# A change to a kernel

A Trainium2 kernel in Tile for eight cores. Each change is traced through the code before it is run; then its result is given, and at the end why.

## The inputs

From the reference program:

~~~python
D_MODEL = 1024
BATCH = 1
SEQ = 512
DEPTH = 1
MEM_LEN = 256
N_BRANCH = 3
MIX_W = D_MODEL // 2
CONV_K = 3
SB_HEADS = 8
SB_HEAD_DIM = MIX_W // SB_HEADS
SB_BLOCK = 128
RET_HEADS = 4
RET_HEAD_DIM = MIX_W // RET_HEADS
RET_CHUNK = 128
XA_HEADS = 4
XA_HEAD_DIM = D_MODEL // XA_HEADS
D_FF = 4 * D_MODEL
ROPE_BASE = 10000.0
EPS = 1e-6
SPLIT_POINTS = tuple(MIX_W * i for i in range(1, 11))
IN_COLS = 10 * MIX_W + N_BRANCH * D_MODEL
kernel_name = "hybrid_gated_conv_stickbreak_retention_block"
_drawn_inputs = setup_float32
def setup_float32(seed: int = 0) -> dict:
    key = jax.random.key(0)
    ks = jax.random.split(key, 20)
    f32 = jnp.float32
    def nrm(k, shape, scale):
        return jax.random.normal(k, shape, f32) * scale
    return {
        "x": nrm(ks[0], (BATCH, SEQ, D_MODEL), 1.0),
        "mem": nrm(ks[1], (BATCH, MEM_LEN, D_MODEL), 1.0),
        "norm_mix_g": 1.0 + nrm(ks[2], (DEPTH, D_MODEL), 0.02),
        "w_in": nrm(ks[3], (DEPTH, D_MODEL, IN_COLS), D_MODEL ** -0.5),
        "b_gate": nrm(ks[4], (DEPTH, N_BRANCH, D_MODEL), 0.02),
        "conv_w": nrm(ks[5], (DEPTH, CONV_K, MIX_W), CONV_K ** -0.5),
        "conv_b": nrm(ks[6], (DEPTH, MIX_W), 0.02),
        "ret_norm_g": 1.0 + nrm(ks[7], (DEPTH, MIX_W), 0.02),
        "w_branch": nrm(ks[8], (DEPTH, N_BRANCH, MIX_W, D_MODEL), MIX_W ** -0.5),
        "w_o": nrm(ks[9], (DEPTH, D_MODEL, D_MODEL), D_MODEL ** -0.5),
        "norm_xa_g": 1.0 + nrm(ks[10], (DEPTH, D_MODEL), 0.02),
        "norm_mem_g": 1.0 + nrm(ks[11], (DEPTH, D_MODEL), 0.02),
        "w_xq": nrm(ks[12], (DEPTH, D_MODEL, D_MODEL), D_MODEL ** -0.5),
        "w_xkv": nrm(ks[13], (DEPTH, D_MODEL, 2 * D_MODEL), D_MODEL ** -0.5),
        "w_xo": nrm(ks[14], (DEPTH, D_MODEL, D_MODEL), D_MODEL ** -0.5),
        "norm_mlp_g": 1.0 + nrm(ks[15], (DEPTH, D_MODEL), 0.02),
        "w_up": nrm(ks[16], (DEPTH, D_MODEL, D_FF), D_MODEL ** -0.5),
        "w_down": nrm(ks[17], (DEPTH, D_FF, D_MODEL), D_FF ** -0.5),
        "final_g": 1.0 + nrm(ks[18], (D_MODEL,), 0.02),
    }
def setup_float32(seed=0):
    import zlib
    import numpy as np
    out = dict(_drawn_inputs(seed))
    spreads = {}
    factors = {'b_gate': 8.0,
     'conv_b': 5.815,
     'ret_norm_g': 8.0,
     'norm_xa_g': 8.0,
     'norm_mem_g': 8.0,
     'norm_mlp_g': 9.959,
     'final_g': 8.51}
    for name, (base, spread) in spreads.items():
        noise = np.random.default_rng([zlib.crc32(name.encode()), seed]).standard_normal(out[name].shape)
        drawn = base * np.exp(spread * noise) if base else spread * noise
        out[name] = __import__('jax').numpy.asarray(drawn.astype(out[name].dtype))
    for name, factor in factors.items():
        out[name] = (out[name] * factor).astype(out[name].dtype)
    return out
def setup_inputs():
    return {k: jnp.asarray(v).astype(jnp.bfloat16) for k, v in setup_float32(0).items()}
~~~

## The kernel

This version passes the check below. Lines that stand in the diff are not repeated here, as marked.

~~~python
import math
import numpy as np
import ml_dtypes
import concourse.bass as bass
from concourse import mybir
BF = mybir.dt.bfloat16
FH = mybir.dt.float16
F32 = mybir.dt.float32
AF = mybir.ActivationFunctionType
ALU = mybir.AluOpType
AX = mybir.AxisListType
G8 = [list(range(8))]
EPS = 1e-6
bf16 = ml_dtypes.bfloat16
def input_shard_spec():
    c = ("core_a", "core_b", "hbm")
    return {"w_up": (None, None, c), "w_down": (None, c, None)}
def _consts():
    ident = np.eye(128)
    rot = np.zeros((128, 128))
    for d in range(64):
        rot[d + 64, d] = -1.0
        rot[d, d + 64] = 1.0
    sel = np.zeros((128, 64))
    for d in range(64):
        sel[64 + d, d] = 1.0
    r = np.arange(128)
    negl = np.where(r[:, None] >= r[None, :], -1.0, 0.0)
    neg1 = -np.ones((128, 128))
    one = np.ones((128, 128))
    strict = np.where(r[:, None] < r[None, :], 1.0, 0.0)
    negbig = np.where(r[:, None] < r[None, :], 0.0, -1e30)
    cols = np.concatenate([ident, rot, sel, negl, neg1, one, strict, negbig], axis=1)
    pos = np.arange(512, dtype=np.float64)
    inv = 10000.0 ** (-np.arange(0, 128, 2, dtype=np.float64) / 128)
    ang = pos[:, None] * inv[None, :]
    cos = np.concatenate([np.cos(ang).T, np.cos(ang).T], 0)
    sin = np.concatenate([np.sin(ang).T, np.sin(ang).T], 0)
    rel = np.arange(512)[None, :] - r[:, None]
    dec = []
    for h in range(4):
        lg = math.log1p(-(2.0 ** (-5.0 - h)))
        dec.append(np.where(rel >= 0, np.exp(np.maximum(rel, 0) * lg), 0.0) * 128 ** -0.5)
    return cols.astype(bf16), np.concatenate([cos, sin], 1).astype(np.float16), np.stack(dec).astype(np.float32)
def kernel(tc, ins, outs):
    nc = tc.nc
    out = outs[0]
    mm = nc.tensor.matmul
    pid = nc.sync.partition_id()
    hd = nc.sync.snap(pid // 2)
    gpid = nc.gpsimd.partition_id()
    ghd = nc.gpsimd.snap(gpid // 2)
    nc.scalar.preload_act_table_set("natural_log_exp_and_others")
    cols_np, tabs_np, dec_np = _consts()
    cdram = nc.inline_tensor(cols_np, name="ctab")
# ... lines 56 to 72 stand in the diff
        xts = [T(f"xt{q}", [128, 2, 1024], BF) for q in range(2)]
        xr = ins["x"][0].rearrange("(i p) d -> p i d", p=128)
        ct = T("ct", [128, cols_np.shape[1]], BF)
        vrg = T("vrg", [8, 128], BF)
        for i in range(4):
            dma(out=xts[i // 2][:, i % 2, :], in_=xr[:, i, :])
        nc.scalar.dma_start(out=vrg[:], in_=ins["norm_mix_g"].rearrange("o (k p) -> (o k) p", p=128))
        nc.scalar.dma_start(out=ct[:, 0:128], in_=cdram[:, 0:128])
        o = 0
        cdict = {}
        for nme, w in [("ident", 128), ("rot", 128), ("sel", 64), ("negl", 128), ("neg1", 128), ("one", 128), ("strict", 128), ("negbig", 128)]:
            cdict[nme] = ct[:, o:o + w]
            o += w
        ident, rot, sel, negl, neg1, one, strict, negbig = [cdict[k] for k in ("ident", "rot", "sel", "negl", "neg1", "one", "strict", "negbig")]
        vrow = T("vrow", [48, 128], BF)
        nc.gpsimd.memset(vrow[:], 0.0)
        vd = nc.gpsimd.dma_start
        for n, nm in enumerate(["norm_mem_g", "norm_xa_g", "norm_mlp_g"]):
            vd(out=vrow[8 * n + 8:8 * n + 16, :], in_=ins[nm].rearrange("o (k p) -> (o k) p", p=128))
        vd(out=vrow[32:40, :], in_=ins["final_g"].rearrange("(k p) -> k p", p=128))
        vd(out=vrow[40:43, :], in_=ins["b_gate"][0].rearrange("n (t p) -> (n t) p", p=128)[bass.ds(gpid * 3, 3), :])
# ... lines 94 to 99 stand in the diff
        wrk = T("wrk", [128, 8, 128], BF)
        wrg = T("wrg", [128, 8, 128], BF)
        wv = T("wv", [128, 8, 192], BF)
        wsqk = T("wsqk", [128, 8, 128], BF)
        wcch = T("wcch", [128, 8, 128], BF)
        wcb = T("wcb", [128, 8, 64], BF)
        tab = T("tab", [128, 2, 512])
        dec = T("dec", [128, 512], F32)
        dma(out=wsqk[:, :, 0:64], in_=wr[:, :, bass.ds(pid * 64 + 512 * 3, 64)])
        dma(out=wsqk[:, :, 64:128], in_=wr[:, :, bass.ds(pid * 64 + 512 * 4, 64)])
        dma(out=wv[:, :, 64:192], in_=wr[:, :, bass.ds(hd * 128 + 512 * 8, 128)])
        dma(out=wv[:, :, 0:64], in_=wr[:, :, bass.ds(pid * 64 + 512 * 5, 64)])
        dma(out=ct[:, 128:], in_=cdram[:, 128:])
        dma(out=wrq[:], in_=wr[:, :, bass.ds(hd * 128 + 512 * 6, 128)])
        dma(out=wrk[:], in_=wr[:, :, bass.ds(hd * 128 + 512 * 7, 128)])
        dma(out=tab[:].rearrange("p a b -> p (a b)"), in_=tdram[:, :])
        dma(out=dec[:], in_=ddram[bass.ds(hd, 1), :, :].rearrange("o p f -> (o p) f"))
        dma(out=wrg[:], in_=wr[:, :, bass.ds(hd * 128 + 512 * 9, 128)])
        dma(out=wg[:], in_=wr[:, :, bass.ds(pid * 384 + 5120, 384)])
        dma(out=wcch[:, :, 0:64], in_=wr[:, :, bass.ds(pid * 64 + 512, 64)])
        dma(out=wcch[:, :, 64:128], in_=wr[:, :, bass.ds(pid * 64 + 1024, 64)])
        dma(out=wcb[:], in_=wr[:, :, bass.ds(pid * 64, 64)])
        mt = T("mt", [128, 2, 1024], BF)
        dma(out=mt[:], in_=ins["mem"][0].rearrange("(i p) d -> p i d", p=128))
        wkv = T("wkv", [128, 8, 2, 128], BF)
        kvr = ins["w_xkv"][0].rearrange("(k p) f -> p k f", p=128)
        dma(out=wkv[:, :, 0, :], in_=kvr[:, :, bass.ds(pid * 128, 128)])
        dma(out=wkv[:, :, 1, :], in_=kvr[:, :, bass.ds(pid * 128 + 1024, 128)])
        xo = T("xo", [64, 1024], BF)
        dma(out=xo[:], in_=ins["x"][0][bass.ds(pid * 64, 64), :])
        wb01 = T("wb01", [128, 8, 1024], BF)
        wbr = ins["w_branch"][0]
        dma(out=wb01[0:64, :, :], in_=wbr[0].rearrange("(r p) d -> p r d", p=64))
        dma(out=wb01[64:128, :, :], in_=wbr[1].rearrange("(r p) d -> p r d", p=64))
        wb2 = T("wb2", [128, 4, 1024], BF)
        dma(out=wb2[:], in_=wbr[2].rearrange("(r p) d -> p r d", p=128))
        wo = T("wo", [128, 8, 1024], BF)
        wxq = T("wxq", [128, 8, 1024], BF)
        for w, nm in [(wo, "w_o"), (wxq, "w_xq")]:
# ... lines 139 to 147 stand in the diff
        nc.tensor.transpose(gps_[:, 0:8], vrg[:], ident[0:8, 0:8])
        g_mix = T("gmix", [128, 8], F32)
        nc.vector.tensor_copy(g_mix[:], gps_[:, 0:8])
        qsc = T("qsc", [128, 1], F32)
        nc.vector.memset(qsc[0:64, :], 0.125)
        nc.vector.memset(qsc[64:128, :], 1.0)
        epst = T("epst", [128, 1], F32)
        nc.vector.memset(epst[:], EPS)
        def norm_rows(src, nt, g, dst, name):
            ss = T(name + "ss", [128, nt], F32)
            rs = T(name + "rs", [128, nt], F32)
            dgs = [T(f"{name}dg{i}", [128, 128]) for i in range(nt)]
            for i in range(nt):
                jk = wk.tile([128, 512], BF, name="sqj")
                jk2 = wk.tile([128, 512], BF, name="sqj2", bufs=1)
                nc.scalar.activation(jk[:], src[i][:, 0:512], AF.Square, accum_out=ss[:, i:i + 1])
                nc.vector.scalar_tensor_tensor(jk2[:], src[i][:, 512:1024], 1.0, src[i][:, 512:1024], ALU.mult, ALU.mult, accum_out=rs[:, i:i + 1])
                nc.vector.tensor_tensor(rs[:, i:i + 1], rs[:, i:i + 1], ss[:, i:i + 1], ALU.add)
                nc.scalar.activation(rs[:, i:i + 1], rs[:, i:i + 1], AF.Ln, scale=1.0 / 1024, bias=epst[:])
                nc.scalar.activation(rs[:, i:i + 1], rs[:, i:i + 1], AF.Exp, scale=-0.5)
                nc.vector.tensor_scalar(dgs[i][:], ident, rs[:, i:i + 1], None, ALU.mult)
            for k in range(8):
                tp = PS()
                for i in range(nt):
                    mm(tp[:, 128 * i:128 * i + 128], lhsT=src[i][:, 128 * k:128 * k + 128], rhs=dgs[i][:], start=True, stop=True)
                if k % 2 == 0:
# ... lines 174 to 181 stand in the diff
            for k in range(8):
                mm(ps, lhsT=w[:, k, :], rhs=hT[k], start=k == 0, stop=k == 7)
            return ps
        def sigm(dst, src, bias, name):
            y = wk.tile([128, 8, 64], F32, name=name)
            nc.vector.tensor_scalar(y[:], src, bias, -30.0, ALU.add, ALU.max)
            nc.scalar.activation(y[:], y[:], AF.Exp, scale=-1.0)
            nc.scalar.activation(y[:], y[:], AF.Ln, bias=1.0)
            nc.scalar.activation(dst, y[:], AF.Exp, scale=-1.0)
        qkp = proj(wsqk)
        qk = T("qk", [128, 512])
        nc.scalar.activation(qk[:], qkp, AF.Copy, scale=qsc[:])
# ... lines 194 to 211 stand in the diff
            b_ = wk.tile([128, 512], FH, name="rb")
            nc.scalar.activation(b_[:], p_, AF.Copy)
            rp = PS()
            mm(rp[:], lhsT=rot, rhs=b_[:], start=True, stop=True)
# ... lines 216 to 258 stand in the diff
            s_ = PS()
            mm(s_[:, 0:W], lhsT=qr[1][:, 128 * j:128 * j + 128], rhs=qr[0][:, 128 * j:512], start=True, stop=True)
# ... lines 261 to 271 stand in the diff
        sg = T("sg", [128, 512])
        nc.vector.scalar_tensor_tensor(sg[:], rgp, vec[:, 43:44], sig[:], ALU.mult, ALU.mult)
        osq = T("osq", [128, 512], BF)
        nc.scalar.activation(osq[:], oret[:], AF.Square)
        varp = PS()
        mm(varp[:], lhsT=one, rhs=osq[:], start=True, stop=True)
        rsd = T("rsd", [128, 512], F32)
        nc.scalar.activation(rsd[:], varp[:], AF.Ln, scale=1.0 / 128, bias=epst[:])
# ... lines 280 to 299 stand in the diff
            for t in range(3):
                mm(gps[t][:], lhsT=wg[:, k, 128 * t:128 * t + 128], rhs=hT[k], start=k == 0, stop=k == 7)
        for t in range(3):
            sigm(gs[:, :, t, :], gps[t][:].rearrange("p (s r) -> p s r", s=8), vec[:, 40 + t:41 + t], "ge")
        gall = T("gall", [128, 8, 192])
        with tc.collective(replica_groups=G8, shared_outs=[gall[:]], sems=1, stream="a") as cc:
            n = cc.remote_dma_broadcast_einops(gall[:], gs[:].rearrange("p s t r -> p s (t r)"), remote_sem=cc.sems[0], rearrange="R p S f -> S p R f")
            cc.wait_inc(cc.sems[0], n, acquire=[gall[:]])
        ball = [T(f"ball{q}", [128, 8, 64]) for q in range(2)]
        with tc.collective(replica_groups=G8, shared_outs=[b_[:] for b_ in ball], sems=2, stream="b") as cc:
            for q, b_ in enumerate([br, brr]):
                n = cc.remote_dma_broadcast_einops(ball[q][:], b_[:], remote_sem=cc.sems[q], rearrange="R p S f -> S p R f")
            for q in range(2):
                cc.wait_inc(cc.sems[q], n, acquire=[ball[q][:]])
        mT = T("mT", [128, 8, 256])
        norm_rows([mt[:, i, :] for i in range(2)], 2, g_mem, [mT[:, k, :] for k in range(8)], "m")
        kvm = T("kvm", [128, 512])
        kp = PS()
        for k in range(8):
            mm(kp[:, 0:256], lhsT=wkv[:, k, 0, :], rhs=mT[:, k, :], start=k == 0, stop=k == 7)
        vp2 = PS()
        for i in range(2):
            for k in range(8):
                mm(vp2[:, 128 * i:128 * i + 128], lhsT=mT[:, k, 128 * i:128 * i + 128], rhs=wkv[:, k, 1, :], start=k == 0, stop=k == 7)
        nc.scalar.activation(kvm[:, 0:256], kp[:, 0:256], AF.Copy)
        nc.vector.tensor_copy(kvm[:, 256:512], vp2[:, 0:256])
        kv = T("kv", [128, 8, 512])
        with tc.collective(replica_groups=G8, shared_outs=[kv[:]], sems=1, stream="c") as cc:
            n = cc.remote_dma_broadcast_einops(kv[:], kvm[:], remote_sem=cc.sems[0], repeat="R p f -> S p R f")
            cc.wait_inc(cc.sems[0], n, acquire=[kv[:]])
        xoT = T("xoT", [128, 8, 64], BF)
        xp = PS(BF)
# ... lines 332 to 477 stand in the diff
~~~

## The check

Each version is built for the chip and then run in the instruction-level simulator with its race detector on. The run must end, and the outputs must be finite and agree with the reference within bounds. A version can fail by a data race, a semaphore race, a deadlock, NaN or inf, wrong values, a read of memory that it has not written, or a refusal by the build. The simulator fills memory that was never written with NaN and refuses most reads of bytes that still belong to an earlier tile. Tile gives a tile its slot at its first write; tiles of one tag take their slots in the order in which the code first writes them, while other ready work may be reordered; a deadlock over slots is found when the kernel is built.

## Change 1, to the kernel above

~~~diff
--- before.py
+++ after.py
@@ -56,17 +56,17 @@
     tdram = nc.inline_tensor(tabs_np, name="rtab")
     ddram = nc.inline_tensor(dec_np, name="dtab")
     sbuf = tc.sbuf_pool(name="sb", bufs=1)
-    psum = tc.psum_pool(name="ps", bufs=8)
+    psum = tc.psum_pool(name="ps", bufs=7)
+    psumj = tc.psum_pool(name="psj", bufs=1)
     wkp = tc.sbuf_pool(name="wk", bufs=2)
-    with sbuf as sb, psum as pp, wkp as wk:
+    with sbuf as sb, psum as pp, psumj as ppj, wkp as wk:
         def PS(dt=F32, shape=None):
             if dt == F32:
                 return pp.tile(shape or [128, 512], F32, tag="ps", name="ps")
             return pp.tile(shape or [128, 1024], dt, tag="ps", name="psb")
-        share = dict(ya="wg", wb01="w16a", wxo="w16a", wo="w16b", wmlp="w16b", uu="mT", mt="mxt", h3a0="xt0", h3a1="xt1",
-                     x1="wrq", x2="wrk", x3="wrg", tm0="sp0", tm1="a0", tm2="sig")
-        share.update({f"pd{q}": f"xxn{q}" for q in range(4)})
-        share.update({f"rd{q}": f"hT{q}" for q in range(4)})
+        share = dict(wb01="w16a", wxo="w16a", wo="w16b", wmlp="w16b", ya0="wrg", ya1="mT",  mt="mxt", h3a0="xt0", h3a1="xt1", rd0="wg",
+                     ball0="wrq", ball1="wrk", tm0="sp0", tm1="a0", tm2="sig")
+        share.update(pd0="hT0", pd1="hT1")
         def T(name, shape, dt=FH):
             return sb.tile(shape, dt, name=name, tag=share.get(name, name))
         dma = nc.sync.dma_start
@@ -94,6 +94,9 @@
         vd(out=vrow[43:44, :], in_=ins["ret_norm_g"].rearrange("o (h p) -> (o h) p", p=128)[bass.ds(ghd, 1), :])
         vd(out=vrow[44:47, 0:64], in_=ins["conv_w"][0][:, bass.ds(gpid * 64, 64)])
         vd(out=vrow[47:48, 0:64], in_=ins["conv_b"][:, bass.ds(gpid * 64, 64)])
+        gfb = T("gfb", [128, 256], BF)
+        for jq in range(4):
+            vd(out=gfb[32 * jq:32 * jq + 32, :], in_=ins["final_g"][256 * jq:256 * jq + 256].unsqueeze(0).to_broadcast([32, 256]))
         wr = ins["w_in"][0].rearrange("(k p) f -> p k f", p=128)
         wg = T("wg", [128, 8, 384], BF)
         wrq = T("wrq", [128, 8, 128], BF)
@@ -139,9 +142,11 @@
             dma(out=w[:], in_=ins[nm][0].rearrange("(k p) d -> p k d", p=128))
         junk = T("junk", [128, 512], BF)
         nc.vector.memset(junk[:], 0.0)
-        jps = PS()
-        for _ in range(14):
-            mm(jps[:], lhsT=junk[:, 0:128], rhs=junk[:], start=True, stop=True)
+        jps = ppj.tile([128, 512], F32, name="jps")
+        def warm(n):
+            for _ in range(n):
+                mm(jps[:], lhsT=junk[:, 0:128], rhs=junk[:], start=True, stop=True)
+        warm(14)
         idh = T("idh", [128, 128])
         nc.vector.tensor_copy(idh[:], ident)
         gps_ = PS(BF)
@@ -174,8 +179,8 @@
                     nc.scalar.activation(dst[k], tp[:, 0:nt * 128], AF.Copy, scale=g[:, k:k + 1])
                 else:
                     nc.vector.tensor_scalar(dst[k], tp[:, 0:nt * 128], g[:, k:k + 1], None, ALU.mult)
-        hTs = [T(f"hT{q}", [128, 2, 512]) for q in range(4)]
-        hT = [hTs[k // 2][:, k % 2, :] for k in range(8)]
+        hTs = [T(f"hT{q}", [128, 4, 512]) for q in range(2)]
+        hT = [hTs[k // 4][:, k % 4, :] for k in range(8)]
         norm_rows([xts[i // 2][:, i % 2, :] for i in range(4)], 4, g_mix, hT, "x")
         def proj(w, m=128, o_=None):
             ps = o_ if o_ is not None else PS()[0:m, :]
@@ -194,18 +199,39 @@
         vsb = T("vsb", [128, 4, 64])
         vrt = T("vrt", [128, 4, 128])
         vmean = T("vmean", [128, 4], F32)
-        for i in range(4):
+        def vproj(i):
             vp = PS()
             for k in range(8):
                 mm(vp[:, 0:192], lhsT=hT[k][:, 128 * i:128 * i + 128], rhs=wv[:, k, :], start=k == 0, stop=k == 7)
             nc.vector.reduce_sum(vmean[:, i:i + 1], vp[:, 64:192], axis=AX.X)
-            nc.vector.tensor_scalar(vmean[:, i:i + 1], vmean[:, i:i + 1], 1.0 / 128, None, ALU.mult)
-            nc.vector.tensor_scalar(vrt[:, i, :], vp[:, 64:192], vmean[:, i:i + 1], None, ALU.subtract)
+            nc.vector.scalar_tensor_tensor(vrt[:, i, :], vmean[:, i:i + 1].to_broadcast([128, 128]), -1.0 / 128, vp[:, 64:192], ALU.mult, ALU.add)
             nc.scalar.activation(vsb[:, i, :], vp[:, 0:64], AF.Copy)
+        vproj(0)
+        vproj(1)
         kps = PS()
         mm(kps[0:64, :], lhsT=sel, rhs=qk[:], start=True, stop=True)
         kT = T("kT", [64, 512])
         nc.vector.tensor_copy(kT[:], kps[0:64, :])
+        zt = [PS() for _ in range(3)]
+        zps = [zt[0][:, 0:512], zt[1][:, 0:384], zt[2][:, 0:256], zt[1][:, 384:512]]
+        sps = [None] * 4
+        for i in reversed(range(4)):
+            W = 512 - 128 * i
+            z = zps[i]
+            mm(z, lhsT=kT[:, 128 * i:128 * i + 128], rhs=qk[0:64, 128 * i:512], start=True, stop=False, skip_group_check=True)
+        for i in reversed(range(4)):
+            W = 512 - 128 * i
+            z = zps[i]
+            t_ = wk.tile([128, 512], F32, name="sbt")
+            nc.vector.tensor_scalar(t_[:, 0:W], z, 30.0, None, ALU.min)
+            nc.scalar.activation(t_[:, 0:W], t_[:, 0:W], AF.Exp)
+            nc.scalar.activation(t_[:, 0:W], t_[:, 0:W], AF.Ln, bias=1.0)
+            s_ = T(f"sp{i}", [128, W])
+            nc.vector.tensor_tensor(s_[:], z, t_[:, 0:W], ALU.max)
+            nc.vector.tensor_tensor(s_[:, 0:128], s_[:, 0:128], strict, ALU.mult)
+            sps[i] = s_
+        vproj(2)
+        vproj(3)
         qr = []
         for n, w in enumerate([wrq, wrk]):
             p_ = proj(w)
@@ -216,43 +242,46 @@
             t1 = wk.tile([128, 512], FH, name="rt1")
             nc.vector.tensor_tensor(t1[:], rp[:], tab[:, 1, :], ALU.mult)
             t2 = wk.tile([128, 512], FH, name="rt2")
-            nc.vector.tensor_tensor(t2[:], b_[:], tab[:, 0, :], ALU.mult)
+            nc.gpsimd.tensor_tensor(t2[:], b_[:], tab[:, 0, :], ALU.mult)
             q_ = T(f"qr{n}", [128, 512])
             nc.vector.tensor_tensor(q_[:], t1[:], t2[:], ALU.add)
             qr.append(q_)
         br = T("br0", [128, 8, 64])
         brr = T("br1", [128, 8, 64])
-        zps, sps = [], []
-        for i in range(4):
-            W = 512 - 128 * i
-            z = PS()
-            mm(z[:, 0:W], lhsT=kT[:, 128 * i:128 * i + 128], rhs=qk[0:64, 128 * i:512], start=True, stop=False, skip_group_check=True)
-            t_ = wk.tile([128, 512], F32, name="sbt")
-            nc.vector.tensor_scalar(t_[:, 0:W], z[:, 0:W], 30.0, None, ALU.min)
-            nc.scalar.activation(t_[:, 0:W], t_[:, 0:W], AF.Exp)
-            nc.scalar.activation(t_[:, 0:W], t_[:, 0:W], AF.Ln, bias=1.0)
-            s_ = T(f"sp{i}", [128, W])
-            nc.vector.tensor_tensor(s_[:], z[:, 0:W], t_[:, 0:W], ALU.max)
-            nc.vector.tensor_tensor(s_[:, 0:128], s_[:, 0:128], strict, ALU.mult)
-            zps.append(z)
-            sps.append(s_)
-        osb = PS()
+        vps = PS(BF)
+        nc.tensor.transpose(vps[:, 0:48], vrow[:], ident[0:48, 0:48])
+        vec = T("vec", [128, 48], F32)
+        nc.vector.tensor_copy(vec[:], vps[:, 0:48])
+        g_mem, g_xa, g_mlp, g_fin = [vec[:, 8 * n:8 * n + 8] for n in range(1, 5)]
+        a_s = [None] * 4
         for i in reversed(range(4)):
             W = 512 - 128 * i
             z = zps[i]
             mm(z[:, 0:128], lhsT=ident, rhs=negbig, start=False, stop=False, skip_group_check=True)
-            for j in range(i + 1, 4):
+            for j in reversed(range(i + 1, 4)):
                 mm(z[:, 128 * (j - i):W], lhsT=neg1, rhs=sps[j][:], start=False, stop=False, skip_group_check=True)
-            mm(z[:, 0:W], lhsT=negl, rhs=sps[i][:], start=False, stop=True, skip_group_check=True)
-        a_s = []
-        for i in range(4):
-            W = 512 - 128 * i
+            mm(z, lhsT=negl, rhs=sps[i][:], start=False, stop=True, skip_group_check=True)
             a_ = T(f"a{i}", [128, W])
-            nc.scalar.activation(a_[:], zps[i][:, 0:W], AF.Exp)
-            a_s.append(a_)
-        for i in range(4):
+            nc.scalar.activation(a_[:], z, AF.Exp)
+            a_s[i] = a_
+        osb = PS()
+        for n, i in enumerate([0, 1, 2, 3]):
             mm(osb[64:128, 128 * i:512], lhsT=vsb[:, i, :], rhs=a_s[i][:], start=i == 0, stop=i == 3, skip_group_check=True)
         nc.vector.tensor_copy(br[64:128, :, :], osb[64:128, :].rearrange("p (s r) -> p s r", s=8))
+        ccp = proj(wcch)
+        cch = T("cch", [128, 512])
+        nc.scalar.activation(cch[:], ccp, AF.Copy)
+        cbp = proj(wcb, 64)
+        chp = PS()
+        mm(chp[0:64, :], lhsT=sel, rhs=cch[:], start=True, stop=True)
+        u = T("u", [64, 514])
+        nc.vector.memset(u[:, 0:2], 0.0)
+        nc.vector.tensor_tensor(u[:, 2:514], chp[0:64, :], cch[0:64, :], ALU.mult)
+        cv = T("cv", [64, 512], F32)
+        nc.vector.tensor_scalar(cv[:], u[:, 0:512], vec[0:64, 44:45], vec[0:64, 47:48], ALU.mult, ALU.add)
+        nc.vector.scalar_tensor_tensor(cv[:], u[:, 1:513], vec[0:64, 45:46], cv[:], ALU.mult, ALU.add)
+        nc.vector.scalar_tensor_tensor(cv[:], u[:, 2:514], vec[0:64, 46:47], cv[:], ALU.mult, ALU.add)
+        nc.vector.tensor_tensor(br[0:64, :, :], cbp.rearrange("p (s r) -> p s r", s=8), cv[:].rearrange("p (s r) -> p s r", s=8), ALU.mult)
         oret = PS()
         for j in range(4):
             W = 512 - 128 * j
@@ -261,11 +290,6 @@
             sm = wk.tile([128, 512], FH, name="sm")
             nc.vector.tensor_tensor(sm[:, 0:W], s_[:, 0:W], dec[:, 0:W], ALU.mult)
             mm(oret[:, 128 * j:512], lhsT=vrt[:, j, :], rhs=sm[:, 0:W], start=j == 0, stop=j == 3, skip_group_check=True)
-        vps = PS(BF)
-        nc.tensor.transpose(vps[:, 0:48], vrow[:], ident[0:48, 0:48])
-        vec = T("vec", [128, 48], F32)
-        nc.vector.tensor_copy(vec[:], vps[:, 0:48])
-        g_mem, g_xa, g_mlp, g_fin = [vec[:, 8 * n:8 * n + 8] for n in range(1, 5)]
         rgp = proj(wrg)
         sig = T("sig", [128, 512])
         sigm(sig[:].rearrange("p (s r) -> p s r", s=8), rgp.rearrange("p (s r) -> p s r", s=8), 0.0, "ge")
@@ -280,20 +304,6 @@
         nc.scalar.activation(rsd[:], rsd[:], AF.Exp, scale=-0.5)
         nc.vector.tensor_tensor(rsd[:], rsd[:], sg[:], ALU.mult)
         nc.vector.tensor_tensor(brr[:], oret[:].rearrange("p (s r) -> p s r", s=8), rsd[:].rearrange("p (s r) -> p s r", s=8), ALU.mult)
-        ccp = proj(wcch)
-        cch = T("cch", [128, 512])
-        nc.scalar.activation(cch[:], ccp, AF.Copy)
-        cbp = proj(wcb, 64)
-        chp = PS()
-        mm(chp[0:64, :], lhsT=sel, rhs=cch[:], start=True, stop=True)
-        u = T("u", [64, 514])
-        nc.vector.memset(u[:, 0:2], 0.0)
-        nc.vector.tensor_tensor(u[:, 2:514], chp[0:64, :], cch[0:64, :], ALU.mult)
-        cv = T("cv", [64, 512], F32)
-        nc.vector.tensor_scalar(cv[:], u[:, 0:512], vec[0:64, 44:45], vec[0:64, 47:48], ALU.mult, ALU.add)
-        nc.vector.scalar_tensor_tensor(cv[:], u[:, 1:513], vec[0:64, 45:46], cv[:], ALU.mult, ALU.add)
-        nc.vector.scalar_tensor_tensor(cv[:], u[:, 2:514], vec[0:64, 46:47], cv[:], ALU.mult, ALU.add)
-        nc.vector.tensor_tensor(br[0:64, :, :], cbp.rearrange("p (s r) -> p s r", s=8), cv[:].rearrange("p (s r) -> p s r", s=8), ALU.mult)
         gs = T("gs", [128, 8, 3, 64])
         gps = [PS() for _ in range(3)]
         for k in range(8):
@@ -332,146 +342,195 @@
         for k in range(8):
             nc.tensor.transpose(xp[:, 64 * k:64 * k + 64], xo[:, 128 * k:128 * k + 128], ident[0:64, 0:64])
         nc.vector.tensor_copy(xoT[:].rearrange("p k r -> p (k r)"), xp[:, 0:512])
+        LN64 = math.log(64.0)
+        bq = T("bq", [128, 1], F32)
+        nc.vector.memset(bq[:], LN64 - math.log(16.0))
+        b2 = T("b2", [128, 1], F32)
+        nc.vector.memset(b2[:], LN64)
+        gs64 = T("gs64", [128, 16], F32)
+        nc.vector.tensor_scalar(gs64[:, 0:8], g_xa, 1.0 / 64, None, ALU.mult)
+        nc.vector.tensor_scalar(gs64[:, 8:16], g_mlp, 1.0 / 64, None, ALU.mult)
         ga = gall[:].rearrange("p r (t f) -> p (r t) f", t=3)
-        up = [PS() for _ in range(3)]
-        for j in range(8):
-            js, jc = slice(64 * j, 64 * j + 64), slice(128 * j, 128 * j + 128)
-            for r in range(8):
-                mm(up[0][:, js], lhsT=wb01[0:64, r, jc], rhs=ball[0][0:64, r, :], start=r == 0, stop=r == 7)
-                mm(up[1][:, js], lhsT=wb01[64:128, r, jc], rhs=ball[0][64:128, r, :], start=r == 0, stop=r == 7)
-            for h in range(4):
-                mm(up[2][:, js], lhsT=wb2[:, h, jc], rhs=ball[1][:, 2 * h, :], start=h == 0, stop=h == 3)
-        mg = T("mg", [128, 8, 64])
-        tm = [T(f"tm{n}", [128, 8, 64]) for n in range(3)]
-        for hf in range(2):
-            hs = slice(4 * hf, 4 * hf + 4)
-            for n in range(3):
-                nc.vector.tensor_tensor(tm[n][:, hs, :], up[n][:].rearrange("p (j r) -> p j r", j=8)[:, hs, :], ga[:, 8 * n + 4 * hf:8 * n + 4 * hf + 4, :], ALU.mult)
-            nc.vector.tensor_tensor(tm[0][:, hs, :], tm[0][:, hs, :], tm[1][:, hs, :], ALU.add)
-            nc.vector.tensor_tensor(mg[:, hs, :], tm[0][:, hs, :], tm[2][:, hs, :], ALU.add)
-        def lin(w, src):
-            ps = PS()
-            for j in range(8):
-                for k in range(8):
-                    mm(ps[:, 64 * j:64 * j + 64], lhsT=w[:, k, 128 * j:128 * j + 128], rhs=src[:, k, :], start=k == 0, stop=k == 7)
-            return ps[:].rearrange("p (j r) -> p j r", j=8)
-        def norm_cols(xin, g, dst, name):
-            sq = wk.tile([128, 8, 64], BF, name="nsq")
-            nc.scalar.activation(sq[:], xin[:], AF.Square)
-            xg = wk.tile([128, 8, 64], F32, name="nxg")
-            nc.vector.tensor_tensor(xg[:], xin[:], g.unsqueeze(2).to_broadcast([128, 8, 64]), ALU.mult)
-            sp = PS()
-            for k in range(8):
-                mm(sp[:, 0:64], lhsT=one, rhs=sq[:, k, :], start=k == 0, stop=k == 7)
-            rs = wk.tile([128, 64], F32, name="nrs")
-            nc.scalar.activation(rs[:], sp[:, 0:64], AF.Ln, scale=1.0 / 1024, bias=epst[:])
-            nc.scalar.activation(rs[:], rs[:], AF.Exp, scale=-0.5)
-            nc.vector.tensor_tensor(dst[:], xg[:], rs[:].unsqueeze(1).to_broadcast([128, 8, 64]), ALU.mult)
-        y = lin(wo, mg)
         wxo = T("wxo", [128, 8, 1024], BF)
-        dma(out=wxo[:], in_=ins["w_xo"][0].rearrange("(k p) d -> p k d", p=128))
         wmlp = T("wmlp", [128, 8192], BF)
         wup = wmlp[:, 0:4096].rearrange("p (k d) -> p k d", k=8)
         wdn = wmlp[:, 4096:8192].rearrange("p (k d) -> p k d", k=4)
-        dma(out=wup, in_=ins["w_up"][0].rearrange("(k p) d -> p k d", p=128))
-        dma(out=wdn, in_=ins["w_down"][0].rearrange("(k p) d -> p k d", p=128))
-        x1 = T("x1", [128, 8, 64], F32)
-        nc.vector.tensor_tensor(x1[:], y, xoT[:], ALU.add)
-        h2 = T("h2", [128, 8, 64])
-        norm_cols(x1, g_xa, h2, "n1")
-        qp = lin(wxq, h2)
-        qx = T("qx", [128, 8, 64])
-        nc.scalar.activation(qx[:], qp, AF.Copy)
-        sc = PS()
-        for hl in range(2):
-            for dk in range(2):
+        H4 = [slice(0, 4), slice(4, 8)]
+        def P4():
+            return PS()[:, 0:256].rearrange("p (j r) -> p j r", j=4)
+        def half(name, dt=FH, n=2):
+            return [T(f"{name}{q}", [128, 4, 64], dt) for q in range(n)]
+        def lin(w, src, order):
+            ps = [P4(), P4()]
+            for a in range(2):
+                for j in range(8):
+                    for n, k in enumerate(order[4 * a:4 * a + 4]):
+                        mm(ps[j // 4][:, j % 4, :], lhsT=w[:, k, 128 * j:128 * j + 128], rhs=src[k], start=a == 0 and n == 0, stop=a == 1 and n == 3, skip_group_check=True)
+            return ps
+        with tc.manual_schedule(engines={mybir.EngineType.PE}):
+            up = [[P4(), P4()] for _ in range(3)]
+            warm(4)
+            for j in range(8):
+                jc = slice(128 * j, 128 * j + 128)
+                for r in range(8):
+                    mm(up[0][j // 4][:, j % 4, :], lhsT=wb01[0:64, r, jc], rhs=ball[0][0:64, r, :], start=r == 0, stop=r == 7)
+                    mm(up[1][j // 4][:, j % 4, :], lhsT=wb01[64:128, r, jc], rhs=ball[0][64:128, r, :], start=r == 0, stop=r == 7)
+            for j in range(8):
+                jc = slice(128 * j, 128 * j + 128)
+                for h in range(4):
+                    mm(up[2][j // 4][:, j % 4, :], lhsT=wb2[:, h, jc], rhs=ball[1][:, 2 * h, :], start=h == 0, stop=h == 3)
+            dma(out=wxo[:], in_=ins["w_xo"][0].rearrange("(k p) d -> p k d", p=128))
+            mg = half("mg")
+            tm = [half(f"tm{n}_") for n in range(3)]
+            for hf in range(2):
+                for n in range(2):
+                    nc.vector.tensor_tensor(tm[n][hf][:], up[n][hf], ga[:, 8 * n + 4 * hf:8 * n + 4 * hf + 4, :], ALU.mult)
+                nc.vector.tensor_tensor(tm[0][hf][:], tm[0][hf][:], tm[1][hf][:], ALU.add)
+            for hf in range(2):
+                nc.vector.tensor_tensor(tm[2][hf][:], up[2][hf], ga[:, 16 + 4 * hf:20 + 4 * hf, :], ALU.mult)
+                nc.vector.tensor_tensor(mg[hf][:], tm[0][hf][:], tm[2][hf][:], ALU.add)
+            warm(4)
+            y = lin(wo, [mg[k // 4][:, k % 4, :] for k in range(8)], range(8))
+            dma(out=wup, in_=ins["w_up"][0].rearrange("(k p) d -> p k d", p=128))
+            dma(out=wdn, in_=ins["w_down"][0].rearrange("(k p) d -> p k d", p=128))
+            x1, xg, sq1 = half("x1", F32), half("xg"), half("sq1_", BF)
+            for hf in range(2):
+                nc.vector.tensor_tensor(x1[hf][:], y[hf], xoT[:, H4[hf], :], ALU.add)
+                nc.vector.tensor_tensor(xg[hf][:], x1[hf][:], gs64[:, 4 * hf:4 * hf + 4].unsqueeze(2).to_broadcast([128, 4, 64]), ALU.mult)
+                nc.scalar.activation(sq1[hf][:], x1[hf][:], AF.Square)
+            warm(3)
+            qp = lin(wxq, [xg[k // 4][:, k % 4, :] for k in range(8)], range(8))
+            rsp = PS()
+            for k in range(8):
+                mm(rsp[:, 0:1], lhsT=sq1[k // 4][:, k % 4, :].unsqueeze(1).to_broadcast([128, 2, 64]), rhs=one[:, 0:1], start=k == 0, stop=k == 7)
+            rs1 = T("rs1", [128, 1], F32)
+            nc.scalar.activation(rs1[:], rsp[:, 0:1], AF.Ln, scale=1.0 / 1024, bias=epst[:])
+            nc.scalar.activation(rs1[:], rs1[:], AF.Exp, scale=-0.5, bias=bq[:])
+            nrs1 = T("nrs1", [128, 1], F32)
+            nc.vector.tensor_scalar(nrs1[:], rs1[:], -1.0, None, ALU.mult)
+            qx = half("qx")
+            nc.scalar.activation(qx[0][:], qp[0], AF.Copy)
+            nc.vector.tensor_copy(qx[1][:], qp[1])
+            warm(2)
+            sc = [PS()[:, 0:256] for _ in range(2)]
+            for hl in range(2):
+                for dk in range(2):
+                    for hh in range(2):
+                        mm(sc[hl][64 * hh:64 * hh + 64, :], lhsT=qx[hh][:, 2 * hl + dk, :], rhs=kv[:, 4 * hh + 2 * hl + dk, 0:256], start=dk == 0, stop=dk == 1)
+            warm(6)
+            mx, sm2, pe_, pT, ox = T("mx", [128, 2], F32), T("sm2", [128, 2], F32), [], [], []
+            for hl in range(2):
+                nc.vector.reduce_max(mx[:, hl:hl + 1], sc[hl], axis=AX.X)
+                nc.vector.tensor_tensor(mx[:, hl:hl + 1], mx[:, hl:hl + 1], nrs1[:], ALU.mult)
+                p_ = T(f"pe{hl}", [128, 256])
+                nc.scalar.activation(p_[:], sc[hl], AF.Exp, scale=rs1[:], bias=mx[:, hl:hl + 1], accum_out=sm2[:, hl:hl + 1])
+                nc.vector.reciprocal(sm2[:, hl:hl + 1], sm2[:, hl:hl + 1])
+                nc.vector.tensor_scalar(p_[:], p_[:], sm2[:, hl:hl + 1], None, ALU.mult)
+                pe_.append(p_)
+            for hl in range(2):
+                ptp = PS(FH)
+                for m in range(2):
+                    nc.tensor.transpose(ptp[:, 128 * m:128 * m + 128], pe_[hl][:, 128 * m:128 * m + 128], idh[:])
+                t_ = T(f"pT{hl}", [128, 2, 128])
+                nc.vector.tensor_copy(t_[:].rearrange("p a b -> p (a b)"), ptp[:, 0:256])
+                pT.append(t_)
+            for hl in range(2):
+                op = P4()
                 for hh in range(2):
-                    h = 2 * hh + hl
-                    mm(sc[64 * hh:64 * hh + 64, 256 * hl:256 * hl + 256], lhsT=qx[:, 2 * h + dk, :], rhs=kv[:, 2 * h + dk, 0:256], start=dk == 0, stop=dk == 1)
-        mx = T("mx", [128, 2], F32)
-        nc.vector.reduce_max(mx[:], sc[:].rearrange("p (a m) -> p a m", a=2), axis=AX.X)
-        nmx = T("nmx", [128, 2], F32)
-        nc.vector.tensor_scalar(nmx[:], mx[:], -1.0 / 16, None, ALU.mult)
-        pe_ = T("pe", [128, 2, 256])
-        sm2 = T("sm2", [128, 2], F32)
-        for hl in range(2):
-            nc.scalar.activation(pe_[:, hl, :], sc[:, 256 * hl:256 * hl + 256], AF.Exp, scale=1.0 / 16, bias=nmx[:, hl:hl + 1], accum_out=sm2[:, hl:hl + 1])
-        rc = T("rc", [128, 2], F32)
-        nc.vector.reciprocal(rc[:], sm2[:])
-        for hl in range(2):
-            nc.vector.tensor_scalar(pe_[:, hl, :], pe_[:, hl, :], rc[:, hl:hl + 1], None, ALU.mult)
-        ptp = PS(FH)
-        for b in range(4):
-            nc.tensor.transpose(ptp[:, 128 * b:128 * b + 128], pe_[:].rearrange("p a m -> p (a m)")[:, 128 * b:128 * b + 128], idh[:])
-        pT = T("pT", [128, 4, 128])
-        nc.vector.tensor_copy(pT[:].rearrange("p a b -> p (a b)"), ptp[:, 0:512])
-        op = PS()
-        for h in range(4):
-            hh, hl = h // 2, h % 2
-            for dk in range(2):
-                j = 2 * h + dk
-                for m in range(2):
-                    mm(op[:, 64 * j:64 * j + 64], lhsT=kv[:, j, 256 + 128 * m:384 + 128 * m], rhs=pT[:, 2 * hl + m, 64 * hh:64 * hh + 64], start=m == 0, stop=m == 1)
-        ox = T("ox", [128, 8, 64])
-        nc.scalar.activation(ox[:], op[:].rearrange("p (j r) -> p j r", j=8), AF.Copy)
-        y2 = lin(wxo, ox)
-        x2 = T("x2", [128, 8, 64], F32)
-        nc.vector.tensor_tensor(x2[:], y2, x1[:], ALU.add)
-        h3 = T("h3", [128, 8, 64])
-        norm_cols(x2, g_mlp, h3, "n2")
-        h3a = [T(f"h3a{q}", [128, 8, 256]) for q in range(2)]
-        with tc.collective(replica_groups=G8, shared_outs=[a_[:] for a_ in h3a], sems=2, stream="d") as cc:
+                    for dk in range(2):
+                        j = 4 * hh + 2 * hl + dk
+                        for m in range(2):
+                            mm(op[:, 2 * hh + dk, :], lhsT=kv[:, j, 256 + 128 * m:384 + 128 * m], rhs=pT[hl][:, m, 64 * hh:64 * hh + 64], start=m == 0, stop=m == 1)
+                o_ = T(f"ox{hl}", [128, 4, 64])
+                nc.scalar.activation(o_[:], op, AF.Copy)
+                ox.append(o_)
+            warm(2)
+            y2 = lin(wxo, [ox[(k // 2) % 2][:, 2 * (k // 4) + k % 2, :] for k in range(8)], [0, 1, 4, 5, 2, 3, 6, 7])
+            x2, sq2 = half("x2", F32), half("sq2_", BF)
+            xg3 = T("xg3", [128, 2, 8, 32])
+            for hf in range(2):
+                nc.vector.tensor_tensor(x2[hf][:], y2[hf], x1[hf][:], ALU.add)
+                gb = gs64[:, 8 + 4 * hf:12 + 4 * hf].unsqueeze(2).to_broadcast([128, 4, 32])
+                for q in range(2):
+                    nc.vector.tensor_tensor(xg3[:, q, H4[hf], :], x2[hf][:, :, 32 * q:32 * q + 32], gb, ALU.mult)
+                nc.scalar.activation(sq2[hf][:], x2[hf][:], AF.Square)
+            x2s = T("x2s", [128, 2, 8, 32], F32)
+            for hf in range(2):
+                nc.scalar.activation(x2s[:, :, H4[hf], :], x2[hf][:].rearrange("p k (q c) -> p q k c", q=2), AF.Copy, scale=1.0 / 64)
+            r2p = PS()
+            for k in range(8):
+                mm(r2p[:, 0:64], lhsT=one, rhs=sq2[k // 4][:, k % 4, :], start=k == 0, stop=k == 7)
+            rs2 = T("rs2", [128, 2, 32], F32)
+            nc.scalar.activation(rs2[:].rearrange("p q c -> p (q c)"), r2p[:, 0:64], AF.Ln, scale=1.0 / 1024, bias=epst[:])
+            nc.scalar.activation(rs2[:], rs2[:], AF.Exp, scale=-1.0, bias=b2[:])
+            h3a = [T(f"h3a{q}", [128, 8, 256]) for q in range(2)]
+            with tc.collective(replica_groups=G8, shared_outs=[a_[:] for a_ in h3a], sems=2, stream="d") as cc:
+                for q in range(2):
+                    n = cc.remote_dma_broadcast_einops(h3a[q][:], xg3[:, q, :, :].rearrange("p k c -> p (k c)"), remote_sem=cc.sems[q], repeat="R p f -> S p R f")
+                for q in range(2):
+                    cc.wait_inc(cc.sems[q], n, acquire=[h3a[q][:]])
+            warm(12)
+            uu = [T(f"uu{q}", [128, 4, 256], BF) for q in range(2)]
             for q in range(2):
-                n = cc.remote_dma_broadcast_einops(h3a[q][:], h3[:, 4 * q:4 * q + 4, :].rearrange("p k r -> p (k r)"), remote_sem=cc.sems[q], repeat="R p f -> S p R f")
+                hv = h3a[q][:].rearrange("p r (k c) -> p k r c", k=8)
+                for f2 in range(2):
+                    ps = PS()[:].rearrange("p (f n) -> p f n", f=2)
+                    for ff in range(2):
+                        f = 2 * f2 + ff
+                        for k in range(8):
+                            mm(ps[:, ff, :], lhsT=wup[:, k, 128 * f:128 * f + 128], rhs=hv[:, k], start=k == 0, stop=k == 7)
+                    rl = wk.tile([128, 2, 256], FH, name="rl")
+                    nc.scalar.activation(rl[:], ps, AF.Relu)
+                    nc.vector.tensor_tensor(uu[q][:, 2 * f2:2 * f2 + 2, :], rl[:], rl[:], ALU.mult)
+            pd = [T(f"pd{q}", [128, 8, 8, 32], BF) for q in range(2)]
+            rd = [T(f"rd{q}", [128, 8, 256], BF) for q in range(2)]
+            with tc.collective(replica_groups=G8, shared_outs=[r_[:] for r_ in rd], sems=2, stream="e") as cc:
+                for q in range(2):
+                    for j2 in range(4):
+                        ps = PS()[:].rearrange("p (j n) -> p j n", j=2)
+                        for jj in range(2):
+                            j = 2 * j2 + jj
+                            for f in range(4):
+                                mm(ps[:, jj, :], lhsT=wdn[:, f, 128 * j:128 * j + 128], rhs=uu[q][:, f, :], start=f == 0, stop=f == 3)
+                        dv = pd[q][:, :, 2 * j2:2 * j2 + 2, :]
+                        sv = ps.rearrange("p j (s c) -> p s j c", s=8)
+                        if j2 % 2 == 0:
+                            nc.scalar.activation(dv, sv, AF.Copy)
+                        else:
+                            nc.vector.tensor_copy(dv, sv)
+                    n = cc.remote_dma_broadcast_einops(rd[q][:], pd[q][:].rearrange("p s j c -> p s (j c)"), remote_sem=cc.sems[q], rearrange="R p S f -> S p R f")
+                for q in range(2):
+                    cc.wait_inc(cc.sems[q], n, acquire=[rd[q][:]])
+            ya = [T(f"ya{q}", [128, 8, 256], BF) for q in range(2)]
+            yr = [T(f"yr{q}", [128, 256], BF) for q in range(2)]
+            with tc.collective(replica_groups=G8, shared_outs=[y_[:] for y_ in ya], sems=2, stream="f") as cc:
+                for q in range(2):
+                    if q:
+                        warm(6)
+                    sp = PS()[:, 0:256]
+                    for r in range(8):
+                        mm(sp, lhsT=ident, rhs=rd[q][:, r, :], start=r == 0, stop=r == 7)
+                    t3 = T(f"t3{q}", [128, 8, 32], F32)
+                    nc.vector.tensor_tensor(t3[:], sp.rearrange("p (j c) -> p j c", j=8), rs2[:, q, :].unsqueeze(1).to_broadcast([128, 8, 32]), ALU.mult)
+                    x3 = T(f"x3{q}", [128, 8, 32])
+                    nc.vector.tensor_tensor(x3[:], t3[:], x2s[:, q, :, :], ALU.add)
+                    sq3 = T(f"sq3{q}", [128, 8, 32], BF)
+                    nc.scalar.activation(sq3[:], x3[:], AF.Square)
+                    tp = PS(FH)
+                    for j in range(8):
+                        jq, jl = j // 2, j % 2
+                        nc.tensor.transpose(tp[32 * jq:32 * jq + 32, 128 * jl:128 * jl + 128], x3[:, j, :], idh[:])
+                    rp = PS()
+                    for k in range(8):
+                        mm(rp[:, 0:1], lhsT=sq3[:, k, :].unsqueeze(1).to_broadcast([128, 4, 32]), rhs=one[:, 0:1], start=k == 0, stop=k == 7)
+                    rs3 = T(f"rs3{q}", [128, 1], F32)
+                    nc.scalar.activation(rs3[:], rp[:, 0:1], AF.Ln, scale=4.0, bias=epst[:])
+                    nc.scalar.activation(rs3[:], rs3[:], AF.Exp, scale=-0.5, bias=b2[:])
+                    nc.vector.scalar_tensor_tensor(yr[q][:], tp[:, 0:256], rs3[:], gfb[:], ALU.mult, ALU.mult)
+                    n = cc.remote_dma_broadcast_einops(ya[q][:], yr[q][:], remote_sem=cc.sems[q], repeat="R p f -> S p R f")
+                for q in range(2):
+                    cc.wait_inc(cc.sems[q], n, acquire=[ya[q][:]])
             for q in range(2):
-                cc.wait_inc(cc.sems[q], n, acquire=[h3a[q][:]])
-        h3v = [a_[:].rearrange("p r (k c) -> p r k c", k=4) for a_ in h3a]
-        uu = T("uu", [128, 4, 512], BF)
-        ups = [PS() for _ in range(4)]
-        for q in range(2):
-            for f in range(4):
-                for k in range(4 * q, 4 * q + 4):
-                    mm(ups[f][:], lhsT=wup[:, k, 128 * f:128 * f + 128], rhs=h3v[q][:, :, k - 4 * q, :], start=k == 0, stop=k == 7)
-        for f in range(4):
-            p_ = ups[f]
-            rl = wk.tile([128, 512], F32, name="rl")
-            nc.scalar.activation(rl[:], p_[:], AF.Relu)
-            nc.vector.tensor_tensor(uu[:, f, :], rl[:], rl[:], ALU.mult)
-        NP = 4
-        pd = [T(f"pd{q}", [128, 8, 128], BF) for q in range(NP)]
-        rd = [T(f"rd{q}", [128, 8, 128], BF) for q in range(NP)]
-        sp = PS()
-        with tc.collective(replica_groups=G8, shared_outs=[r_[:] for r_ in rd], sems=NP, stream="e") as cc:
-            for q in range(NP):
-                for jj in range(2):
-                    j = 2 * q + jj
-                    p_ = PS()
-                    for f in range(4):
-                        mm(p_[:], lhsT=wdn[:, f, 128 * j:128 * j + 128], rhs=uu[:, f, :], start=f == 0, stop=f == 3)
-                    pv = p_[:].rearrange("p (s r) -> p s r", s=8)
-                    if j % 2 == 0:
-                        nc.scalar.activation(pd[q][:, :, 64 * jj:64 * jj + 64], pv, AF.Copy)
-                    else:
-                        nc.vector.tensor_copy(pd[q][:, :, 64 * jj:64 * jj + 64], pv)
-                n = cc.remote_dma_broadcast_einops(rd[q][:], pd[q][:], remote_sem=cc.sems[q], rearrange="R p S f -> S p R f")
-            for q in range(NP):
-                cc.wait_inc(cc.sems[q], n, acquire=[rd[q][:]])
-        for q in range(NP):
-            for r in range(8):
-                mm(sp[:, 128 * q:128 * q + 128], lhsT=ident, rhs=rd[q][:, r, :], start=r == 0, stop=r == 7)
-        x3 = T("x3", [128, 8, 64], F32)
-        nc.vector.tensor_tensor(x3[:], sp[:].rearrange("p (j r) -> p j r", j=8), x2[:], ALU.add)
-        yo = T("yo", [128, 8, 64], BF)
-        norm_cols(x3, g_fin, yo, "n3")
-        tp = PS(BF)
-        for j in range(8):
-            jh, jl = j // 4, j % 4
-            nc.tensor.transpose(tp[64 * jh:64 * jh + 64, 128 * jl:128 * jl + 128], yo[:, j, :], ident)
-        yr = T("yr", [128, 512], BF)
-        nc.vector.tensor_copy(yr[:], tp[:, 0:512])
-        ya = T("ya", [128, 8, 512], BF)
-        with tc.collective(replica_groups=G8, shared_outs=[ya[:]], sems=1, stream="f") as cc:
-            n = cc.remote_dma_broadcast_einops(ya[:], yr[:], remote_sem=cc.sems[0], repeat="R p f -> S p R f")
-            cc.wait_inc(cc.sems[0], n, acquire=[ya[:]])
-        for jh in range(2):
-            dma(out=out[0].rearrange("(r p) d -> p r d", p=64)[:, :, 512 * jh:512 * jh + 512], in_=ya[64 * jh:64 * jh + 64, :, :])
+                for jq in range(4):
+                    eng = nc.sync if jq % 2 == 0 else nc.scalar
+                    eng.dma_start(out=out[0].rearrange("(r p) d -> p r d", p=64)[32 * q:32 * q + 32, :, 256 * jq:256 * jq + 256], in_=ya[q][32 * jq:32 * jq + 32, :, :])
~~~

### Trace

1. The hunks in order:
- Pools: `psum` goes from 8 to 7 slots and `psumj` holds 1. The tag sharing is rewritten (`ya0`, `ya1`, `rd0`, `ball0`, `ball1`, `pd0`, `pd1`).
- `gfb` is loaded by four broadcast DMAs.
- `jps` becomes a permanent bank written by `warm(n)`.
- `hTs` becomes two tiles of four k.
- `vproj` replaces the v loop. The z matmuls move up and pack four z regions into three banks, with z1 and z3 both in `zt[1]`.
- `t2` moves to gpsimd; `vps`/`vec` and the conv block move up; the `a_` exponentials merge into the accumulate loop.
- The tail is rewritten in halves under `manual_schedule`: a new `lin`, deferred norms, and collectives d, e and f in two pieces.

2. Pools. 7 + 1 banks is the 8 that exist. `warm` writes only `jps`, nothing reads it, and its writers are all TensorE, so no two engines meet in that bank. `junk` is memset before the first `warm(14)`. Closed.

3. Tags. `pd0` is 8·8·32·2 = 4096 B and `hT0` is 4·512·2 = 4096 B. `rd0` is 4096 B in `wg` (8·384·2 = 6144 B). `ya1` is 4096 B in `mT` (8·256·2 = 4096 B). `ya0` is 4096 B and lifts the `wrg` slot from 2048 B. `ball0` is 1024 B in `wrq`. Each earlier owner has its last printed reader before the new owner's first write, and each remote target is named in `shared_outs`. Closed.

4. `vproj`. `vmean` now keeps the sum, and `scalar_tensor_tensor` computes sum·(-1/128) + v. It has one PSUM input and one SBUF input, which VectorE allows. The moved `t2` reads `b_` and `tab`, both in SBUF, so GpSimd may take it. Closed.

5. z packing. The lines are `zps = [zt[0][:, 0:512], zt[1][:, 0:384], zt[2][:, 0:256], zt[1][:, 384:512]]` and, for i = 3, 2, 1, 0, `mm(z, ..., start=True, stop=False, skip_group_check=True)`. Does a later start disturb an open group? Trip i=3 writes `zt[1]` columns 384:512 with start and sets their bits. Trip i=2 goes to `zt[2]`. Trip i=1 writes `zt[1]` columns 0:384 with start. The Trainium skill's PSUM page states that `first_mm` clears the written-bits of the whole 2 KiB bank on the quadrants it writes, while leaving the data. `lhsT` has 128 columns, so all four quadrants are covered. After i=1 the bits of columns 384:512 are clear although z3's logits are still there.

6. Following z3. The softplus chain reads the data, which is intact, so `sps[3]` is right. In the accumulate loop, i=3 comes first: `mm(z[:, 0:128], lhsT=ident, rhs=negbig, start=False, ...)`. Its bits are clear, so this matmul overwrites z3 with `negbig` and sets the bits. `negl`·`sps[3]` then adds. The result is mask minus cumulative softplus, without the logits. `a_s[3]` is exp of that, finite and wrong on the 128x128 diagonal block of queries 384 to 511. TensorE completes its matmuls in issue order, and the code writes i=3 before i=1. If both starts were swapped by the scheduler, z1 would lose its logits instead, which is no better.

7. The other z regions. z0 and z2 own their banks: one start each, later matmuls accumulate. For i=1, `ident`/`negbig` on columns 0:128 finds bits set by its own start and adds. Only one region of the shared bank is lost.

8. `lin`. The loop is a outer, j inner, with `start=a == 0 and n == 0, stop=a == 1 and n == 3, skip_group_check=True`. `ps[0]` is one bank holding j = 0..3 in columns 64j:64j+64.
- a=0, j=0: start, then three adds; columns 0:64 hold k=0..3.
- a=0, j=1: start clears the whole bank's bits, so j=0's bits go; columns 64:128 then gain bits.
- a=0, j=3: start clears again; only columns 192:256 end with bits set.
- a=1, j=0, k=4: no start and a clear bit, so it overwrites; k=5..7 add. Columns 0:64 hold only k=4..7.
- a=1, j=3: bits set, so all eight k are summed.
`ps[1]` behaves the same: j=7 is complete, j=4, 5, 6 keep half.

9. Reach of step 8. `lin(wo, ...)`, `lin(wxq, ...)` and `lin(wxo, ...)` all run it, so six of eight 128-feature blocks lose half of the contraction in the branch output, the query projection and the cross-attention output. Could `skip_group_check` alter the written-bits? Nothing printed says so; its name concerns a check, and the start flags are as written. The old `lin` finished each j before the next start, so it met none of this.

10. Other matmul groups. `up[n][j // 4][:, j % 4, :]` completes its r loop before the next j in that bank; `up[0]` and `up[1]` use separate banks. `sc[hl]` interleaves hh over different quadrants (partitions 0:64 and 64:128), which the same page treats as independent zero regions. `op`, MLP up and down, and `sp` close each group in turn. `osb` and `oret` use one start each over all 512 columns. Closed.

11. Norm algebra. `xg` is scaled 1/64, and `bq` = ln(64/16) restores it with the 1/16 score scale. `rs2` is 64/var, matching relu squared at 1/4096 with x3 at 1/64. `rs3` uses scale 4.0 = 4096/1024 and adds ln 64. Values remain finite under exp, since the max is subtracted.

12. Slots and manual order. `up` takes 6 of 7 slots; `y` needs two and gets them as the products on VectorE drain `up`. `sc` takes two after `qp` and `rsp`. No cycle appears. Each collective uses one of its `cc.sems` per piece, waited once.

13. Weighing. The z3 loss and the `lin` loss both follow from the flags in program order and are certain on any schedule; neither raises an error on the chip. The `lin` loss reaches the output strongly through the residual. No earlier NaN, race or refusal was found. The forecast is finite but wrong values.

Verdict before the run: it gives wrong values (chance of passing: 15 in 100).

### Result

The version was refused by the build.

~~~text
AssertionError: matmul: the stationary operand (lhsT) lowers to [[256, 128], [0, 2], [1, 64]], which must be a [K, M] pattern with exactly one free dimension (got 3 dims including the partition dim); slice or rearrange lhsT so its free dims merge (the compiler back end: "RHS AP can only have one free dimension")
~~~

## Trying a fix

The message refuses a stationary operand that lowers to [[256, 128], [0, 2], [1, 64]]: 128 partitions with a row of 256 elements, then a step of 0 taken twice, then 64 elements. A row of 256 is 4·64, which is a tile of `half("sq1_", BF)`, and the pair 2 and 64 is `.unsqueeze(1).to_broadcast([128, 2, 64])` in the `rsp` matmul of change 1. A step of 0 cannot merge with the run of 64. The `rp` matmul has the same slip over `sq3`, with `[128, 4, 32]`. The repair has to put each token's sum on both 64-partition halves, or on all four 32-partition groups, from a plain [K, M] operand. One matmul per group does so. Each group lies in its own PSUM quadrants, so each start clears no other group. A repeated copy in SBUF would serve too, but costs space.

~~~diff
--- before.py
+++ after.py
@@ -403,5 +403,6 @@
             rsp = PS()
             for k in range(8):
-                mm(rsp[:, 0:1], lhsT=sq1[k // 4][:, k % 4, :].unsqueeze(1).to_broadcast([128, 2, 64]), rhs=one[:, 0:1], start=k == 0, stop=k == 7)
+                for hh in range(2):
+                    mm(rsp[64 * hh:64 * hh + 64, 0:1], lhsT=sq1[k // 4][:, k % 4, :], rhs=one[:, 0:1], start=k == 0, stop=k == 7)
             rs1 = T("rs1", [128, 1], F32)
             nc.scalar.activation(rs1[:], rsp[:, 0:1], AF.Ln, scale=1.0 / 1024, bias=epst[:])
@@ -523,5 +524,6 @@
                     rp = PS()
                     for k in range(8):
-                        mm(rp[:, 0:1], lhsT=sq3[:, k, :].unsqueeze(1).to_broadcast([128, 4, 32]), rhs=one[:, 0:1], start=k == 0, stop=k == 7)
+                        for jq in range(4):
+                            mm(rp[32 * jq:32 * jq + 32, 0:1], lhsT=sq3[:, k, :], rhs=one[:, 0:1], start=k == 0, stop=k == 7)
                     rs3 = T(f"rs3{q}", [128, 1], F32)
                     nc.scalar.activation(rs3[:], rp[:, 0:1], AF.Ln, scale=4.0, bias=epst[:])
~~~

Both stationary operands now have one free dimension, and the outputs start at partitions 0, 32, 64 and 96, as those of `sc` and `tp` do. No tile or slot is added. The refusal should be gone. It hid the losses of steps 5, 6 and 8: later starts in a shared bank clear written-bits of `zt[1]` and of the open sums in `lin`. Wrong values are therefore the likelier result; SBUF space is also tight. Chance of passing: 22 in 100.

The patched version was refused by the build.

~~~text
ValueError: Not enough space for pool "wk" with 21 kb per partition, max_allocated=0 in MemoryType.SB. There was 20.6875 kb per partition left
Pool allocated at kernel.py:62
~~~

### A second try, on top of the first

The first fault is gone; the space one it hid now shows. `wk` asks 21 kb: two slots each of `ge` and `sbt` (2048 B) and of six 1024 B tiles, plus one `sqj2`. Only 20.6875 kb are left, 320 B short. Change 1 renamed the products to `tm0_0` through `tm2_1` by `half(f"tm{n}_")`, while `share` still maps `tm0`, `tm1`, `tm2`, so six new 512 B slots were added. A repair must free 320 B; mapping three of the new names onto `sp0`, `a0` and `sig` frees 1536 B and restores the intended reuse. Their last readers precede the products. Steps 5, 6 and 8 hold as well: in `zt[1]` and in `lin` only a bank's first matmul may carry start, since later ones then find clear bits and overwrite.

~~~diff
--- before.py
+++ after.py
@@ -66,5 +66,5 @@
             return pp.tile(shape or [128, 1024], dt, tag="ps", name="psb")
         share = dict(wb01="w16a", wxo="w16a", wo="w16b", wmlp="w16b", ya0="wrg", ya1="mT",  mt="mxt", h3a0="xt0", h3a1="xt1", rd0="wg",
-                     ball0="wrq", ball1="wrk", tm0="sp0", tm1="a0", tm2="sig")
+                     ball0="wrq", ball1="wrk", tm0_0="sp0", tm1_0="a0", tm2_0="sig")
         share.update(pd0="hT0", pd1="hT1")
         def T(name, shape, dt=FH):
@@ -219,5 +219,5 @@
             W = 512 - 128 * i
             z = zps[i]
-            mm(z, lhsT=kT[:, 128 * i:128 * i + 128], rhs=qk[0:64, 128 * i:512], start=True, stop=False, skip_group_check=True)
+            mm(z, lhsT=kT[:, 128 * i:128 * i + 128], rhs=qk[0:64, 128 * i:512], start=i != 1, stop=False, skip_group_check=True)
         for i in reversed(range(4)):
             W = 512 - 128 * i
@@ -366,5 +366,5 @@
                 for j in range(8):
                     for n, k in enumerate(order[4 * a:4 * a + 4]):
-                        mm(ps[j // 4][:, j % 4, :], lhsT=w[:, k, 128 * j:128 * j + 128], rhs=src[k], start=a == 0 and n == 0, stop=a == 1 and n == 3, skip_group_check=True)
+                        mm(ps[j // 4][:, j % 4, :], lhsT=w[:, k, 128 * j:128 * j + 128], rhs=src[k], start=a == 0 and n == 0 and j % 4 == 0, stop=a == 1 and n == 3, skip_group_check=True)
             return ps
         with tc.manual_schedule(engines={mybir.EngineType.PE}):
~~~

The pools need 1536 B less, against 320 B missing, and the reused slots are at least as large as the 512 B products. One start per bank clears all its bits, so z1 and blocks j=1, 2, 3, 5, 6, 7 begin by overwriting and then add. The z pair relies on the written order, i=3 before i=1. A slot deadlock or a race in the long tail, hidden until now, remains possible. Chance of passing: 66 in 100.

The patched version passed the check.

The run confirms that the build accepts the plain operands and that the pools fit; the patched version was not run on a chip. The patch cures both refusals and gives up none of the change's order. Three products, `tm0_1`, `tm1_1` and `tm2_1`, still hold slots of their own. `start=i != 1` and `j % 4 == 0` were not tested apart, so no run shows wrong values without them.

## Why change 1 failed

The rule for a stationary operand, `[K, M]` with exactly one free dimension, comes from the first message. The kernel before the change had no broadcast `lhsT` in its printed lines: its `norm_cols` used `lhsT=one` with the squares as `rhs`.

The second rule is one of names and space. `T` takes its tag from `share.get(name, name)`, so a tile whose name is no key of `share` gets a slot of its own, and each such slot counts in full in a pool with `bufs=1`. The six product names add 3072 B in this way, but they are not the only growth: `gfb` is new, and the halves `x10` and `x11` no longer share the slot of `wrq`. The second message gives only the total that was short, so freeing any 320 B would have answered it. Before the change the names `tm0`, `tm1` and `tm2` matched their keys.

On a chip. The build refuses this version, so no program exists and nothing reaches a chip.

The trace in hindsight. Step 10, "Other matmul groups", visited neither `rsp` nor `rp`, and step 11 took up the norm algebra without the operands that feed it. Writing out the broadcast `lhsT` as step and count pairs would have shown the step-0 dim.

Step 3 closed the tags without looking for the names `tm0_0` to `tm2_1` in `share`, and without a total of the SBUF pools; step 12 counted PSUM slots alone. Step 13's "No earlier ... refusal was found" therefore rested on two checks that were not made.

Steps 5, 6 and 8 do follow from the printed flags and the PSUM page: z3 loses its logits, and six of eight blocks in `lin` lose half their contraction. In the patched version `start=i != 1` leaves the clear of the shared z bank to i=3, and `j % 4 == 0` clears each `lin` bank once.

To carry over. When a change makes a broadcast or multi-dim view the `lhsT` of a matmul, write its pattern as [step, count] pairs and check that the free dims merge into one, before weighing what values the accumulation gives. When it renames tiles, check each new name against the tag map and total the pools again.
